# A change to a kernel

A Trainium2 kernel in raw Bass. Each change is traced through the code before it is run; then its result is given, and at the end why.

## The inputs

From the reference program:

~~~python
D_MODEL = 1024
BATCH = 1
SEQ = 256
DEPTH = 2
HEAD_DIM = 64
ROPE_DIM = HEAD_DIM // 4
ROPE_THETA = 500000.0
NORM_EPS = 1e-6
Q_BLOCK = 128
SCALE = HEAD_DIM ** -0.5
NEG = -1e30
FORCE = 1e9
NSA_HEADS = 5
CMP_BLOCK = 32
CMP_STRIDE = 16
CMP_HIDDEN = 128
SLC_BLOCK = 64
SLC_TOPN = 16
WIN = 512
DSA_HEADS = 5
IDX_HEADS = 8
IDX_DIM = 32
IDX_ROPE_DIM = IDX_DIM // 4
DSA_TOPK_MAX = 256
DIL_PAIRS = ((128, 1), (512, 4), (2048, 16))
DIL_HEADS_PER_GROUP = 2
DIL_HEADS = len(DIL_PAIRS) * DIL_HEADS_PER_GROUP
DIL_KEYS = DIL_PAIRS[0][0] // DIL_PAIRS[0][1] + 1
D_MIX = (NSA_HEADS + DSA_HEADS + DIL_HEADS) * HEAD_DIM
D_FF = 2816
CONV_WIDTH = 3
IN_SPLITS = (
    NSA_HEADS * HEAD_DIM,
    HEAD_DIM, HEAD_DIM,
    HEAD_DIM, HEAD_DIM,
    HEAD_DIM, HEAD_DIM,
    3 * NSA_HEADS,
    DSA_HEADS * HEAD_DIM, HEAD_DIM, HEAD_DIM,
    IDX_HEADS * IDX_DIM, IDX_DIM, IDX_HEADS,
    DIL_HEADS * HEAD_DIM, DIL_HEADS * HEAD_DIM, DIL_HEADS * HEAD_DIM,
)
DEPTH_2 = 1
def setup_inputs(seed=0):
    out = dict(first_inputs(seed))
    for name, value in second_inputs(seed + 1).items():
        if name != "x":
            out[name + "_2"] = value
    return out
def setup_inputs(seed=0):
    import zlib
    import numpy as np
    out = dict(_drawn_inputs(seed))
    spreads = {}
    factors = {'cmp_pos': 4.847,
     'conv_b': 3.905,
     'lru_b_a_2': 64.0,
     'lru_b_x_2': 52.181,
     'hgrn_norm_2': 3.982,
     'lru_conv_b_2': 4.097}
    for name, (base, spread) in spreads.items():
        noise = np.random.default_rng([zlib.crc32(name.encode()), seed]).standard_normal(out[name].shape)
        drawn = base * np.exp(spread * noise) if base else spread * noise
        out[name] = jnp.asarray(drawn.astype(out[name].dtype))
    for name, factor in factors.items():
        out[name] = (out[name] * factor).astype(out[name].dtype)
    return out
~~~

## The kernel

This version passes the check below. Parts that the changes do not touch are left out, as marked.

~~~python
from contextlib import ExitStack
from itertools import zip_longest
import numpy as np
import concourse.bass as bass
from concourse import mybir
F32 = mybir.dt.float32
F32R = mybir.dt.float32r
BF16 = mybir.dt.bfloat16
ALU = mybir.AluOpType
ACT = mybir.ActivationFunctionType
AX = mybir.AxisListType
D = 1024
L = 256
# ... lines 14 to 30 left out
def second_layout():
    at, n = {}, 0
    for name, w in (("lp", 8), ("lcw", 8), ("lcb", 2), ("psc", 2),
# ... lines 34 to 105 left out
    def wait_ge(self, sem, value):
        if self.seen.get(sem.name, 0) < value:
            self.e.wait_ge(sem, value)
            self.seen[sem.name] = value
# ... lines 110 to 114 left out
def program(nc, wst, prm, msk, prm2, gains, lvl, xt, x, out):
    ctx = ExitStack()
    with ctx:
# ... lines 118 to 132 left out
        hb2 = sb("hb2", [128, 8, 2, L], F32R)
        hh, hl = hb2[:, :, 0, :], hb2[:, :, 1, :]
# ... lines 135 to 145 left out
        E = sb("E", [128, 4, 512])
# ... lines 147 to 154 left out
        PB = [ctx.enter_context(nc.psum_tensor(f"pb{i}", [128, 512], F32)) for i in range(8)]
# ... lines 156 to 183 left out
        norm_of = {n: nscr[i % 2] for i, n in enumerate(
            [("n1", 0), ("n2", 0), ("n1", 1), ("n2", 1), "final", ("mp", 2), "post1", ("lp", 2), "post2"])}
# ... lines 186 to 203 left out
        hidden = E[:, 3, 0:256]
# ... lines 205 to 212 left out
        ks, qs = (E[:, i, :].rearrange("p (f q) -> p f q", f=2) for i in range(2))
        dd = [E[:, 2 + i, :].rearrange("p (f q) -> p f q", f=2) for i in range(2)]
# ... lines 215 to 223 left out
        ua, uu = (E[:, i, :].rearrange("p (f q) -> p f q", f=2) for i in range(2))
# ... lines 225 to 246 left out
        def merged_at(b):
            if b >= 2:
                return hh[:, 2 * b:2 * b + 2, :], hl[:, 2 * b:2 * b + 2, :]
            return (mg[:, 0, :, :], mg[:, 1, :, :]) if b else (gh[:, 0, :, :], gl[:, 0, :, :])
        def mixed_at(b):
            if b < 2:
                return gh[:, b, :, :], gl[:, b, :, :]
            return hh[:, 2 * b:2 * b + 2, :], hl[:, 2 * b:2 * b + 2, :]
# ... lines 255 to 273 left out
        (hi, squares, diag, hh_done, proj0, qk_a, gate_exp, relu, tanh_h, exped, pt_a, last_v, ce_turned, mix_hh, act,
         ff_low, ff_cc, ff_tanh, gh_done, gated, normed_a, sums_hi, tokens_hi) = act_all = signals(
            SQ, "hi squares diag hh_done proj0 qk_a gate_exp relu tanh_h exped pt_a last_v ce_turned mix_hh act "
                "ff_low ff_cc ff_tanh gh_done gated normed_a sums_hi tokens_hi")
        (lo_v, x_new, mean_sq, hl_done, proj1, roped, qk_v, zeroed, pos_done, scored, cmp_v, maxed, normed, selected,
         mix_hl, pt_v, dve, ff_sum, ff_conv, ff_glu, gl_done, level_w, picked, b_used, divisor, sums_lo, tokens_sum, tokens_lo,
         total) = dve_all = signals(
            VQ, "lo_v x_new mean_sq hl_done proj1 roped qk_v zeroed pos_done scored cmp_v maxed normed selected "
                "mix_hl pt_v dve ff_sum ff_conv ff_glu gl_done level_w picked b_used divisor sums_lo tokens_sum "
# ... lines 283 to 319 left out
        ups = [tile_at[2, "up", j, 0] for j in range(16)]
# ... lines 321 to 323 left out
        def split_slot(m):
            if m in ups:
                return nth[ups[ups.index(m) % 2]] % SPL
            if m == downs[15]:
                return split_slot(ups[14])
# ... lines 329 to 331 left out
        def slot_before(m):
            if m in ups[2:]:
                return ups[ups.index(m) - 2]
            if m == downs[15]:
                return ups[14]
# ... lines 337 to 396 left out
        def weights_at(j):
            i = 2 * (j // 2 % 3) + j % 2
            return E[:, i, :] if i < 4 else XN[:, 0, 512 * (i - 4):512 * (i - 4) + 512]
# ... lines 400 to 405 left out
            on_act = k == NS and (j % 2 or len(hs) == 1 and t == 0) or k == DI and t == 1 and j % 2
            return normed_a if on_act else normed
        def third(i):
            return (2 * THIRD - 2 + i, 0, 0), (2 * THIRD - 2 + i, 1, 1), (2 * THIRD + i, 0, 2)
        def segments(j):
            k, t, hs = jobs[j]
            return [(q, h) for h in hs for q in ((SL, WI) if k == NS else (k,))]
        def columns(j):
            return [segment(q, h, jobs[j][1])[0] for q, h in segments(j)]
        OUTB = {(0, 0): 4, (1, 0): 5, (0, 1): 0, (1, 1): 1}
        DOWNB = {(t, n): 4 + 2 * t + n for t in range(2) for n in range(2)}
        LAST_DOWN = (10, 10, 15)
        TURNB = {"n1": ((2, 3), (4, 5)), "n2": ((2, 3), (6, 7)), "mp": ((2, 3), (0, 1)), "lp": ((2, 3), (4, 5))}
        def squared(n, t, h):
            if n[0] == "mp":
                return E[:, 2 + t, :] if h else XN[:, 1, 512 * t:512 * t + 512]
            if n[0] == "lp":
                return E[:, 2 + t, :] if h else rl[:, t, :]
            return XN[:, t, 512 * h:512 * h + 512]
        def stream_ready(n, t, h):
            name, l = n
            if name == "n2":
                return x_new[("out", l), t, h]
            if name == "lp":
                return x_new["post1", t, h]
            return x_new[("down", l - 1), t, h] if l else (s_x, 16)
        def last_down(l, t, n):
# ... lines 433 to 439 stand in the diff
            x1, x2 = view[:, :, :, 0:r2], view[:, :, :, r2:2 * r2]
            tb = [w[:, 0:n].rearrange("p (t h r) -> p t h r", t=2, r=r2) for w in room]
            def tab(name):
                return par(name).rearrange("p (t r) -> p t r", t=2).unsqueeze(2).broadcast_to([128, 2, nh, r2])
            e.tensor_tensor(tb[0], x1, tab(cos), ALU.mult)
            e.tensor_tensor(tb[1], x2, tab(sin), ALU.mult)
            e.tensor_tensor(tb[2], x2, tab(cos), ALU.mult)
            e.tensor_tensor(tb[3], x1, tab(sin), ALU.mult).then_inc(*step())
            q.wait_ge(*q.prev)
            e.tensor_tensor(x1, tb[0], tb[1], ALU.subtract)
            e.tensor_tensor(x2, tb[2], tb[3], ALU.add).then_inc(*done)
        def tensor_program(e):
            q = TQ
            free = [None] * 8
            def bank_free(b):
                if free[b] is not None:
                    q.wait_ge(*free[b])
            def weights_ready(m):
                q.wait_ge(*hi[m])
                for low in lows(m):
                    q.wait_ge(*low)
            def keep_warm(bank, *widths):
                q.wait_ge(*dve["warm"])
                bank_free(bank)
                for w in widths:
                    mm = e.matmul(PB[bank][:, 0:w], PT[:, 1, 0:128], PT[:, 1, 0:w], start=True, stop=True)
                mm.then_inc(*warm_mm())
            def cleared(*banks):
                q.wait_ge(*zero_g["sums"])
                for b in banks:
                    bank_free(b)
                    e.matmul(PB[b][:, :], PT[:, 1, 0:128], PT[:, 1, :], start=True, stop=False)
            def turn_half(n, h, *ts):
                for t in ts:
                    q.wait_ge(*stream_ready(n, t, h))
                    for i in range(4):
                        b = TURNB[n[0]][h][i // 2]
                        if t == 0 and i % 2 == 0:
                            bank_free(b)
# ... lines 479 to 481 left out
                        if t and i % 2:
                            mm.then_inc(*turned(n, 2 * h + i // 2))
                            free[b] = hl_done[n, k]
            def tokens_half(m, t, bank, k0, first, last, ready, high_first=None, between=None,
                            source=lambda k: (hh[:, k, :], hl[:, k, :]), ks=(0, 1, 2, 3)):
                wh, wl = (w.rearrange("p (k c) -> p k c", k=4) for w in parts(m))
                s, o = slice(t * 128, t * 128 + 128), PB[bank][:, :]
                weights_ready(m)
                if first:
                    bank_free(bank)
                for k in ks:
                    high, low = source(k0 + k)
                    if not high_first:
                        q.wait_ge(*ready[k0 + k])
# ... lines 496 to 498 left out
                    mm = e.matmul(o, high[:, s], wl[:, k, :], start=False, stop=False)
# ... lines 500 to 503 left out
                for k in range(4) if high_first else ():
                    q.wait_ge(*ready[k0 + k])
# ... lines 506 to 508 left out
            def very_first(m, banks, ready):
                wh, wl = (w.rearrange("p (k c) -> p k c", k=4) for w in parts(m))
                for pair in range(2):
                    for t in range(2):
                        s, o = slice(128 * t, 128 * t + 128), PB[banks[t]][:, :]
                        bank_free(banks[t])
                        for k in (2 * pair, 2 * pair + 1):
                            q.wait_ge(*(hi[m] if k == 3 else hi["quarter", k]))
                            q.wait_ge(*ready[k])
                            e.matmul(o, hh[:, k, s], wh[:, k, :], start=k == 0, stop=False)
                            e.matmul(o, hl[:, k, s], wh[:, k, :], start=False, stop=False)
                for t in range(2):
                    s, o = slice(128 * t, 128 * t + 128), PB[banks[t]][:, :]
                    for k in range(4):
                        q.wait_ge(*(lo_v[m] if k == 3 else lo_v["quarter", k]))
                        mm = e.matmul(o, hh[:, k, s], wl[:, k, :], start=False, stop=False)
                    mm.then_inc(*(used(m) if t else half_used(m)))
            def weights_high_first(m, banks, k0, pieces, ready):
                wh, wl = (w.rearrange("p (k c) -> p k c", k=4) for w in parts(m))
                for t in range(2):
                    s, o = slice(128 * t, 128 * t + 128), PB[banks[t]][:, :]
                    for k in range(4):
                        q.wait_ge(*pieces[k // 2])
                        q.wait_ge(*ready[k0 + k])
                        e.matmul(o, hh[:, k0 + k, s], wh[:, k, :], start=False, stop=False)
                        e.matmul(o, hl[:, k0 + k, s], wh[:, k, :], start=False, stop=False)
                q.wait_ge(*lo_of(m)[m])
                for t in range(2):
                    s, o = slice(128 * t, 128 * t + 128), PB[banks[t]][:, :]
                    for k in range(4):
                        mm = e.matmul(o, hh[:, k0 + k, s], wl[:, k, :], start=False, stop=k == 3)
                    mm.then_inc(*(used(m) if t else half_used(m)))
            def by_tokens(m, banks, k0, first, last, ready, **source):
                for t in range(2):
                    tokens_half(m, t, banks[t], k0, first, last, ready, **source)
            def features(m, bank, j, k0, k1, ready):
                wh, wl = (w.rearrange("p (k c) -> p k c", k=8) for w in parts(m))
                if k0 == 0 and j == 0:
                    weights_ready(m)
                    bank_free(bank)
                o = PB[bank][:, j * L:j * L + L]
                s = slice(j * 128, j * 128 + 128)
                for k in range(k0, k1):
                    q.wait_ge(*ready[k])
                    e.matmul(o, wh[:, k, s], hh[:, k, :], start=k == 0, stop=False)
                    e.matmul(o, wh[:, k, s], hl[:, k, :], start=False, stop=False)
                    mm = e.matmul(o, wl[:, k, s], hh[:, k, :], start=False, stop=k == 7)
                if k1 == 8:
                    mm.then_inc(*(used(m) if j else half_used(m)))
            def features_high_first(m, bank, ready, high):
                wh, wl = (w.rearrange("p (k c) -> p k c", k=8) for w in parts(m))
                weights_ready(m)
                bank_free(bank)
                o = PB[bank][:, 0:L]
                for k in range(8):
                    q.wait_ge(*high[k // 2])
                    e.matmul(o, wh[:, k, 0:128], hh[:, k, :], start=k == 0, stop=False)
                    e.matmul(o, wl[:, k, 0:128], hh[:, k, :], start=False, stop=False)
                for k in range(8):
                    q.wait_ge(*ready[k])
                    mm = e.matmul(o, wh[:, k, 0:128], hl[:, k, :], start=False, stop=k == 7)
                mm.then_inc(*half_used(m))
            def by_features(m, bank, ready):
                for j in range(2):
                    features(m, bank, j, 0, 8, ready)
            def wide_features(m, bank, j, k0, k1, ready):
                wh, wl = (w.rearrange("p (k c) -> p k c", k=8) for w in parts(m))
                if k0 == 0:
                    if j == 0:
                        weights_ready(m)
                    bank_free(bank)
                s = slice(j * 128, j * 128 + 128)
                both, high = PB[bank][:, :], PB[bank][:, 0:L]
                for k in range(k0, min(k1, 7)):
                    q.wait_ge(*ready[k])
                    e.matmul(both, wh[:, k, s], hb2[:, k, :, :].rearrange("p i q -> p (i q)"), start=k == 0, stop=False)
                    e.matmul(high, wl[:, k, s], hh[:, k, :], start=False, stop=False)
                if k1 == 8:
                    q.wait_ge(*ready[7])
                    e.matmul(high, wl[:, 7, s], hh[:, 7, :], start=False, stop=False)
                    mm = e.matmul(both, wh[:, 7, s], hb2[:, 7, :, :].rearrange("p i q -> p (i q)"), start=False, stop=True)
                    mm.then_inc(*(used(m) if j else half_used(m)))
            def wide_by_k(m, banks, ready, high):
                behind = 2
                wh, wl = (w.rearrange("p (k c) -> p k c", k=8) for w in parts(m))
                blocks = [(slice(j * 128, j * 128 + 128), PB[banks[j]]) for j in range(2)]
                weights_ready(m)
                for i in range(8 + behind):
                    if i < 8:
                        q.wait_ge(*high[i])
                        for s, b in blocks:
                            e.matmul(b[:, 0:L], wl[:, i, s], hh[:, i, :], start=False, stop=False)
                    k = i - behind
                    if k >= 0:
                        q.wait_ge(*ready[k])
                        for j, (s, b) in enumerate(blocks):
                            mm = e.matmul(b[:, :], wh[:, k, s], hb2[:, k, :, :].rearrange("p i q -> p (i q)"), start=False,
                                          stop=k == 7)
                            if k == 7:
                                mm.then_inc(*(used(m) if j else half_used(m)))
            def wide(m, banks, ready):
                wh, wl = (w.rearrange("p (k c) -> p k c", k=8) for w in parts(m))
                blocks = [(slice(j * 128, j * 128 + 128), PB[banks[j]]) for j in range(2)]
                q.wait_ge(*hi[m])
                for (s, b), bank in zip(blocks, banks):
                    bank_free(bank)
                    for k in range(7):
                        q.wait_ge(*ready[k])
                        e.matmul(b[:, :], wh[:, k, s], hb2[:, k, :, :].rearrange("p i q -> p (i q)"), start=k == 0, stop=False)
                q.wait_ge(*ready[7])
                q.wait_ge(*lo_of(m)[m])
                for s, b in blocks:
                    for k in range(8):
                        e.matmul(b[:, 0:L], wl[:, k, s], hh[:, k, :], start=False, stop=False)
# ... lines 623 to 641 stand in the diff
                wh, wl = (w.rearrange("p (k c) -> p k c", k=4) for w in parts(m))
                sh, sl = (w.rearrange("p (k c) -> p k c", k=3) for w in sums_parts(j))
                ah, al = (g[:, j % 2, :, :].rearrange("p f (t q) -> p t f q", t=2) for g in (gh, gl))
                th_, tl_ = (g[j % 2].rearrange("p (i q) -> p i q", i=4) for g in (tokens_high, tokens_low))
                pair = {1: (ah[:, 0, 0, :], al[:, 0, 0, :], wh[:, 0, :], wl[:, 0, :]),
                        2: (ah[:, 0, 1, :], al[:, 0, 1, :], wh[:, 1, :], wl[:, 1, :]),
                        4: (ah[:, 1, 1, :], al[:, 1, 1, :], wh[:, 2, :], wl[:, 2, :]),
                        3: (th_[:, 3, :], tl_[:, 3, :], wh[:, 3, :], wl[:, 3, :]),
                        5: (th_[:, 1, :], tl_[:, 1, :], sh[:, 0, :], sl[:, 0, :]),
                        6: (th_[:, 2, :], tl_[:, 2, :], sh[:, 1, :], sl[:, 1, :]),
                        7: (th_[:, 0, :], tl_[:, 0, :], sh[:, 2, :], sl[:, 2, :])}
                for n in names:
                    if n in (1, 2, 4):
                        weights_ready(m)
                        q.wait_ge(*gl_done[m])
                    else:
                        q.wait_ge(*tokens_lo[j])
                    if n in (5, 6):
                        q.wait_ge(*sums_lo[j])
                    if n == 7:
                        q.wait_ge(*sums_lo_g[j])
                    if j == 15 and n in (4, 3):
                        q.wait_ge(*right_lo_g[15])
                    b = PRODUCTB[n]
                    if j == 0:
                        bank_free(b)
                    o, (high, low, w_high, w_low) = PB[b][:, :], pair[n]
# ... lines 669 to 675 left out
            def down(m, j, last):
                wh, wl = (w.rearrange("p (k c) -> p k c", k=2) for w in parts(m))
                weights_ready(m)
                q.wait_ge(*gl_done[m])
                if j == 0:
                    for b in range(4, 8):
                        bank_free(b)
                for t in range(2):
                    s = slice(128 * t, 128 * t + 128)
                    for k in range(2):
                        ah, al = gh[:, j % 2, k, s], gl[:, j % 2, k, s]
                        for n in range(2):
# ... lines 688 to 690 left out
                            e.matmul(o, ah, wl[:, k, c], start=False, stop=False)
                            mm = e.matmul(o, al, wh[:, k, c], start=False, stop=last and k == 1)
                    mm.then_inc(*(used(m) if t else half_used(m)))
            def down_quarter(l, t, n):
                j = LAST_DOWN[l]
                m = tile_at[l, "down", j, 0]
                wh, wl = (w.rearrange("p (k c) -> p k c", k=2) for w in parts(m))
# ... lines 698 to 700 left out
                for k in range(2):
                    e.matmul(o, gh[:, j % 2, k, s], wh[:, k, c], start=False, stop=False)
                    e.matmul(o, gh[:, j % 2, k, s], wl[:, k, c], start=False, stop=False)
                    mm = e.matmul(o, gl[:, j % 2, k, s], wh[:, k, c], start=False, stop=k == 1)
                mm.then_inc(*(used(m) if t and n else half_used(m, t, n)))
                if l < 2:
                    free[DOWNB[t, n]] = x_new[("down", l), t, n]
            def spread_scales(n, bank):
                l = n[1]
                q.wait_ge(*ones_set[min(l, 1)])
                bank_free(bank)
# ... lines 712 to 715 left out
                free[bank] = dve[l, "spread"]
            def layer(l):
# ... lines 718 to 720 left out
                def project(b, k, banks):
                    by_tokens(tile_at[l, "in", b, k], banks, 4 * k, k == 0, k == 1, n1)
                    if k:
                        free[banks[0]], free[banks[1]] = proj(l, b, 0), proj(l, b, 1)
# ... lines 725 to 727 left out
                def transposed(first, last):
                    q.wait_ge(s_ident, 16)
                    for n in range(first, last + 1):
                        b = PAIRB[n]
                        bank_free(b)
# ... lines 733 to 736 left out
                        free[b] = qk(l, n)
                def indexer(t):
# ... lines 739 to 741 left out
                    for h in range(4):
                        bank_free(4 + h)
# ... lines 744 to 749 left out
                    for h in range(4):
                        free[4 + h] = relu[l, t, h]
                def compress():
                    q.wait_ge(*pos_done[l])
                    q.wait_ge(*zeroed["PT"])
                    bank_free(4)
# ... lines 756 to 770 left out
                else:
# ... lines 772 to 774 left out
                    free[0], free[1] = proj(l, 0, 0), proj(l, 0, 1)
# ... lines 776 to 804 left out
                for j in range(11):
# ... lines 806 to 809 left out
                    free[0], free[1], free[2], free[3] = (ff_sum[l, j, i] for i in range(4))
# ... lines 811 to 815 left out
            def attention(l, transposed, evicted):
                n1 = [hl_done[("n1", l), k] for k in range(8)]
                mix = [mix_hl[l, k // 2] for k in range(8)]
                def part(b, k, t, ks=(0, 1, 2, 3)):
                    tokens_half(tile_at[l, "in", b, k], t, 6 + t, 4 * k, k == 0, k == 1, n1, ks=ks)
                    if k and ks[-1] == 3:
                        free[6 + t] = proj(l, b, t)
# ... lines 823 to 848 left out
                def scores(p):
                    js = halves_of(p)
                    q.wait_ge(s_msk, 16)
                    for j in js:
# ... lines 853 to 859 left out
                        bank_free(j % 2)
# ... lines 861 to 872 left out
                    for j in js:
                        free[j % 2] = exped[l, j]
                def turned(p):
                    for j in halves_of(p):
                        b, n = 2 + j % 2, len(segments(j)) * (jobs[j][1] + 1) * 128
                        q.wait_ge(*norm_done(j)[l, j])
                        bank_free(b)
# ... lines 880 to 882 left out
                        free[b] = pt_done(j)[l, j]
# ... lines 884 to 897 left out
                def values(p, *banks):
# ... lines 899 to 901 left out
                    for b in banks:
                        bank_free(b)
# ... lines 904 to 917 left out
                def keys_and_values():
# ... lines 919 to 923 left out
                    free[4] = cmp_v[l, "vbd"]
                def compressed_scores():
# ... lines 926 to 928 left out
                    bank_free(5)
# ... lines 930 to 934 left out
                    free[5] = cmp_v[l, "scores"]
                def compressed_turned():
                    q.wait_ge(*cmp_v[l, "softmax"])
                    bank_free(5)
# ... lines 939 to 941 left out
                    free[5] = ce_turned[l]
                def last_values():
# ... lines 944 to 946 left out
                    bank_free(7)
                    for k in range(8):
                        q.wait_ge(*n1[k])
                        for low in ((True, False) if k else (False, True)):
                            if low:
                                e.matmul(PB[7][0:64, 0:256], w[:, k, 0, :], hl[:, k, :], start=False, stop=False)
                            else:
                                mm = e.matmul(PB[7][:, 0:256], w[:, k, :, :].rearrange("p i c -> p (i c)"), hh[:, k, :],
                                              start=k == 0, stop=k == 7)
                    mm.then_inc(*used(m))
                def last_values_turned():
# ... lines 958 to 963 left out
                    free[7] = dve[l, "last values"]
# ... lines 965 to 1009 left out
                free[4], free[5] = mix_hl[l, 0], mix_hl[l, 1]
# ... lines 1011 to 1026 left out
                free[4], free[5], free[6], free[7] = (mix_hl[l, b] for b in range(4))
# ... lines 1028 to 1032 left out
                for b, bank in OUTB.items():
                    free[bank] = x_new[("out", l), b[0], b[1]]
                turn_half(("n2", l), 1, 0)
            def second_block():
# ... lines 1037 to 1042 left out
                for h in range(2):
                    for i in range(2):
                        free[TURNB["mp"][h][i]] = dve["scaled", 2 * h + i]
# ... lines 1046 to 1048 left out
                free[4], free[5] = dve["tokens", 0], dve["tokens", 1]
# ... lines 1050 to 1052 left out
                free[6] = dve["log f"]
                q.wait_ge(s_prm2, 16)
                def proj(j, bank, drained):
                    by_features(tile_at[2, "in", j, 0], bank, mp)
                    free[bank] = drained
                def level_products(i):
# ... lines 1059 to 1061 left out
                    bank_free(b)
# ... lines 1063 to 1069 left out
                    free[b] = picked[i, 1]
                def products(i):
# ... lines 1072 to 1074 left out
                    for f in range(2):
                        b = 4 + 2 * (i % 2) + f
                        bank_free(b)
# ... lines 1078 to 1082 left out
                        free[b] = picked[i, f]
                def chunks_between():
                    q.wait_ge(*level_w["between"])
                    for f in range(2):
                        bank_free(4 + f)
                        e.matmul(PB[4 + f][:, 0:256].rearrange("p (h q) -> p h q", h=2), W[1][:, f, 0:128],
                                 Z[0][:, :, f, 128:256], start=True, stop=True).then_inc(*mm_small("between", f))
                        free[4 + f] = act["between", f]
                def scan_values():
                    for t in range(2):
# ... lines 1093 to 1095 left out
                        bank_free(4 + t)
# ... lines 1097 to 1104 left out
                        free[4 + t] = dve["scan out", t]
                def scan_turned():
                    q.wait_ge(*dve["scan gated"])
                    bank_free(6)
# ... lines 1109 to 1114 left out
                    free[6] = gl_done["y", 3]
# ... lines 1116 to 1123 left out
                for i, name in enumerate(("wa", "wx")):
                    wm = par2(name).rearrange("p (f c) -> p f c", f=2)
                    q.wait_ge(*dve["lru conv"])
                    bank_free(6 + i)
# ... lines 1128 to 1130 left out
                    free[6 + i] = act[name]
# ... lines 1132 to 1134 left out
                def pool_mixed():
                    pw = par2("pw").rearrange("p (f c) -> p f c", f=2)
                    q.wait_ge(*dve["pool diff"])
                    bank_free(6)
# ... lines 1139 to 1141 left out
                    free[6] = act["pool out"]
                def gate(n, qq):
# ... lines 1144 to 1146 left out
                    if c:
                        for t in range(2):
                            free[banks[t]] = gated[n, half, t]
                def branch(n, half):
                    m = branch_tile(n, half)
                    c = 0 if n else 1024 * half
                    wh, wl = (w[:, c:c + 1024].rearrange("p (k c) -> p k c", k=2) for w in parts(m))
                    weights_ready(m)
                    q.wait_ge(*gl_done["y", n])
                    for t in range(2):
                        b, s = branch_bank(n, half, t), slice(128 * t, 128 * t + 128)
                        bank_free(b)
                        for kk in range(2):
                            e.matmul(PB[b][:, :], gh[:, n % 2, kk, s], wh[:, kk, :], start=kk == 0, stop=False)
                            e.matmul(PB[b][:, :], gh[:, n % 2, kk, s], wl[:, kk, :], start=False, stop=False)
# ... lines 1162 to 1164 left out
                        free[b] = b_used[n, half, t]
                def merged_turned(half):
                    for t in range(2):
                        q.wait_ge(*b_used[3, half, t, "sum"])
                        for i in range(4):
                            b, c = MERGEB[half][i // 2], 512 * half + 128 * i
                            if t == 0 and i % 2 == 0:
                                bank_free(b)
                            mm = e.transpose(PB[b][:, i % 2 * L + 128 * t:i % 2 * L + 128 * t + 128], MT[:, t, c:c + 128], ident)
                            if t and i % 2:
                                mm.then_inc(*mm_small("merged", 2 * half + i // 2))
                                free[b] = b_used["merged", 2 * half + i // 2]
                for n in range(4):
                    for half in range(2):
                        for qq in gates_of(n == 0, half):
                            gate(n, qq)
                            if n == 0 and qq == 0:
                                pool_mixed()
                            if deep:
                                step = deep.pop(0)
                                if step:
                                    step()
                            if n == 3 and qq == 2:
                                merged_turned(0)
                        branch(n, half)
                merged = [b_used["merged", k // 2] for k in range(8)]
                for k in range(2):
                    for n in range(2):
                        by_tokens(tile_at[2, "out", n, k], (4 + n, 6 + n), 4 * k, k == 0, k == 1, merged,
                                  source=lambda f: tuple(v[:, f % 2, :] for v in merged_at(f // 2)))
                        if k == n == 0:
                            merged_turned(1)
                for (t, n), b in DOWNB.items():
                    free[b] = b_used["post1", t, n]
                lp = [hl_done[("lp", 2), k] for k in range(8)]
                turn_half(("lp", 2), 0, 0)
                turn_half(("lp", 2), 1, 0)
                cleared(0, 1)
                turn_half(("lp", 2), 0, 1)
                turn_half(("lp", 2), 1, 1)
                wide_by_k(ups[0], (0, 1), lp, [hh_done[("lp", 2), "column", k] for k in range(8)])
# ... lines 1206 to 1217 stand in the diff
            layer(0)
            layer(1)
            second_block()
        def scalar_program(e):
            q = SQ
            def split(m):
                if m is None:
                    return
                w = plan[m][5]
                q.wait_ge(*landed(m))
                if slot_before(m) is not None:
                    q.wait_ge(*used[slot_before(m)])
                if is_last(m):
                    e.activation(stacked(m)[:, :, 0, :], raw[:, m % RAW, 0:w].rearrange("p (k c) -> p k c", k=8),
                                 ACT.Copy).then_inc(*hi(m))
                elif in_halves(m):
                    for c, done in ((0, hi("half", m)), (CH // 2, hi(m))):
                        s = slice(c, c + CH // 2)
                        e.activation(whi[:, split_slot(m), s], raw[:, m % RAW, s], ACT.Copy).then_inc(*done)
                else:
                    e.activation(parts(m)[0][:, 0:w], raw[:, m % RAW, 0:w], ACT.Copy).then_inc(*hi(m))
            def ahead(*tile):
                split(two_on(*tile))
            def square(n, t, h):
                q.wait_ge(*stream_ready(n, t, h))
                e.activation(squared(n, t, h), X[:, t, 512 * h:512 * h + 512], ACT.Square, scale=1.0 / 32,
                             accum_out=norm_of[n][:, 2 * t + h:2 * t + h + 1]).then_inc(*squares(n, t, h))
# ... lines 1245 to 1247 left out
            def high_half(n, h, gain):
                q.wait_ge(s_prm, 16)
                for b in (2 * h, 2 * h + 1):
                    q.wait_ge(*turned[n, b])
                    for i in range(2):
                        k = 2 * b + i
                        a = e.activation(hh[:, k, :], PB[TURNB[n[0]][h][b % 2]][:, i * L:i * L + L], ACT.Copy,
                                         scale=gain[:, k:k + 1])
                        if n[0] == "lp":
                            a.then_inc(*hh_done(n, "column", k))
                    if n[0] != "lp":
# ... lines 1259 to 1265 left out
            def layer(l):
# ... lines 1267 to 1280 left out
                def indexer(t):
                    n = 128 * (t + 1)
                    q.wait_ge(*mm_idx[l, t])
                    for h in range(4):
# ... lines 1285 to 1288 left out
                        e.activation(rl[:, h % 2, 0:2 * n], PB[4 + h][:, 0:2 * n], ACT.Relu,
                                     scale=0.0625).then_inc(*relu(l, t, h))
                def high_laid(b):
                    q.wait_ge(s_first, 16)
                    q.wait_ge(s_xt[b // 2], 16)
                    for k in (2 * b, 2 * b + 1):
                        a = e.activation(hh[:, k, :], scaled[:, k, :], ACT.Copy, scale=par("n10")[:, k:k + 1])
# ... lines 1296 to 1359 left out
                for j in range(11):
                    ahead(l, "up", j, 0)
                    for i in range(2):
# ... lines 1363 to 1365 left out
                        e.activation(ua[:, i, :], PB[i][:, L:2 * L], ACT.Copy).then_inc(*ff_low(l, j, i))
# ... lines 1367 to 1369 left out
                    q.wait_ge(*ff_sum[l, j, "scaled"])
# ... lines 1371 to 1374 left out
                    if j:
                        q.wait_ge(*ff_glu[l, j - 1])
                    for i in range(2):
                        q.wait_ge(*(used if i else half_used)[tile_at[l, "up", 11 + j, 0]])
                        e.activation(uu[:, i, :], PB[2 + i][:, L:2 * L], ACT.Copy).then_inc(*ff_low(l, j, 2 + i))
# ... lines 1380 to 1383 left out
                    q.wait_ge(*ff_glu[l, j])
# ... lines 1385 to 1494 left out
            def post_square(n, t, c, done):
                q.wait_ge(*done(t, c))
                e.activation(E[:, 2 * t + c, :], PB[DOWNB[t, c]][:, :], ACT.Square, scale=1.0 / 32,
# ... lines 1498 to 1502 left out
            def second_block():
# ... lines 1504 to 1512 left out
                for b in range(4):
                    q.wait_ge(*dve["scaled", b])
                    q.wait_ge(*used[tile_at[2, "tok", 0, b // 2]])
                    e.activation(hh[:, 2 * b:2 * b + 2, :], scaled[:, 2 * b:2 * b + 2, :], ACT.Copy).then_inc(*hh_done("in", b))
# ... lines 1517 to 1662 left out
                            for t in range(2) if qq % 2 else ():
                                q.wait_ge(*(used if t else half_used)[tile_at[2, "gate", k, qq]])
                                if n >= 2:
                                    q.wait_ge(*(b_used[0, qq // 2, t] if n == 2 else b_used[1, qq // 2, t, "sum"]))
                                e.activation(GT[:, n % 2, t, 512 * (qq // 2):512 * (qq // 2) + 512],
                                             PB[gate_bank(n, qq // 2, t)][:, :], ACT.Tanh,
                                             scale=0.5).then_inc(*gated(n, qq // 2, t))
                            if gates_first:
                                going = next(deep, "end") != "end"
                        if n:
                            ahead(2, "branch", k, half)
                        if n == 1 and half:
                            q.wait_ge(*dve["lru out"])
                            keep_y(2, th[:, :, :])
                ahead(2, "out", 0, 0)
                merged_high(1)
                ahead(2, "out", 1, 0)
                ahead(2, "out", 0, 1)
                summed_by = lambda t, n: (used if t else half_used)[tile_at[2, "out", n, 1]]
                post_square("post1", 0, 0, summed_by)
                post_square("post1", 1, 0, summed_by)
                ahead(2, "out", 1, 1)
                post_square("post1", 0, 1, summed_by)
                post_square("post1", 1, 1, summed_by)
                n = ("lp", 2)
                high_half(n, 0, par2("lp"))
                high_half(n, 1, par2("lp"))
# ... lines 1690 to 1699 stand in the diff
                    e.activation(parts(downs[j])[0], raw[:, downs[j] % RAW, :], ACT.Copy).then_inc(*hi(downs[j]))
                def sums_high(j):
                    q.wait_ge(*summed_w[j])
                    q.wait_ge(*(used[downs[13]] if j == 15 else used[downs[j - 1]] if j else used[last_out]))
                    e.activation(sums_parts(j)[0], sums_at[j % 2], ACT.Copy).then_inc(*sums_hi(j))
                def features_high(j):
                    q.wait_ge(*ff_glu[2, j])
                    if j >= 2:
                        q.wait_ge(*used[downs[j - 2]])
                    e.activation(gh[:, j % 2, :, :], (cc, th)[j % 2][:, :, :], ACT.Copy).then_inc(*gh_done(downs[j]))
                    q.wait_ge(*tokens_sum[j])
                    e.activation(tokens_high[j % 2], token_sums, ACT.Copy).then_inc(*tokens_hi(j))
                quarters_high(0)
                square_half(n, 0)
                square_half(n, 1)
                for j in range(16):
                    if j > 1:
                        quarters_high(j - 1)
                    evict(j, 0)
                    if j:
                        features_high(j - 1)
                    if j == 15:
                        quarters_high(15)
                    if j:
                        sums_high(j - 1)
                    evict(j, 1)
                    if j < 14:
                        split(ups[j + 2])
# ... lines 1728 to 1734 stand in the diff
                    e.activation((E[:, 2, :], E[:, 3, :], rl[:, 0, :], rl[:, 1, :])[i], total_at[t, c], ACT.Square, scale=1.0 / 32,
                                 accum_out=norm_of["post2"][:, 2 * t + c:2 * t + c + 1]).then_inc(*squares("post2", t, c))
            q.wait_ge(*dve["half"])
            e.activation(nscr[1], half, ACT.Copy).then_inc(*act("first"))
            layer(0)
            layer(1)
            second_block()
        def vector_program(e):
            q = VQ
            def split(m):
                if m is None or on_pool(m):
                    return
                w = plan[m][5]
                q.wait_ge(*hi[m])
                if slot_before(m) is not None:
                    q.wait_ge(*used[slot_before(m)])
                s = slice(CH // 2 if low_shared(m) else 0, w)
                high, low = parts(m)
                e.tensor_tensor(low[:, s], raw[:, m % RAW, s], high[:, s].bitcast(F32), ALU.subtract).then_inc(*lo_v(m))
            def ahead(*tile):
                split(two_on(*tile))
            def mean(n, t):
                z = norm_of[n]
                e.scalar_tensor_tensor(z[:, 4 + t:5 + t], z[:, 2 * t:2 * t + 1], 1e-6, z[:, 2 * t + 1:2 * t + 2], ALU.add,
                                       ALU.add).then_inc(*mean_sq(n, t))
            def means(n):
# ... lines 1761 to 1764 left out
            def low_part(n, b, gain):
                q.wait_ge(*(hh_done[n, "column", 2 * b + 1] if n[0] == "lp" else hh_done[n, b]))
                for i in range(2):
                    k = 2 * b + i
                    e.scalar_tensor_tensor(hl[:, k, :], PB[TURNB[n[0]][b // 2][b % 2]][:, i * L:i * L + L], gain[:, k:k + 1],
                                           hh[:, k, :].bitcast(F32), ALU.mult, ALU.subtract).then_inc(*hl_done(n, k))
# ... lines 1771 to 1773 left out
            def summed(l, j, i, dst):
                if l < 2:
                    q.wait_ge(*ff_low[l, j, i])
                    e.tensor_tensor(dst, PB[i][:, 0:L], dst, ALU.add).then_inc(*ff_sum(l, j, i))
                    return
                q.wait_ge(*(used if i else half_used)[tile_at[l, "up", j, 0]])
                e.tensor_reduce(dst, PB[2 * (j % 2) + i][:, :].rearrange("p (h q) -> p q h", h=2), AX.X,
                                ALU.add).then_inc(*ff_sum(l, j, i))
# ... lines 1782 to 1819 left out
            def layer(l):
# ... lines 1821 to 1872 left out
                def low_laid(b):
                    q.wait_ge(*hh_done[n1, b])
                    for k in (2 * b, 2 * b + 1):
                        e.scalar_tensor_tensor(hl[:, k, :], scaled[:, k, :], par("n10")[:, k:k + 1],
                                               hh[:, k, :].bitcast(F32), ALU.mult, ALU.subtract).then_inc(*hl_done(n1, k))
# ... lines 1878 to 1932 left out
                e.memset(E[:, 0:2, 0:272], 0.0).then_inc(*dve(l, "E zero"))
                if l:
                    transposed(2)
                for c in range(2):
                    s = QT[64 * c:64 * c + 64, KCV, :]
                    q.wait_ge(*dve[l, "E zero"])
                    q.wait_ge(*qk_v[l, 2])
                    e.tensor_copy(E[0:64, c, 0:L], s)
                    v = e.tensor_copy(E[64:128, c, 0:L - 1], s[:, 1:L])
                v.then_inc(*dve(l, "E keys"))
                def positions():
                    q.wait_ge(*dve[l, "E keys"])
                    for c in range(2):
                        o = PT[:, c, 0:256].rearrange("p (j n) -> p j n", j=16)
                        for hf in range(2):
                            sap = E[:, c, 16 * hf:16 * hf + 256].rearrange("p (n j i) -> p i j n", n=16, j=8, i=2)[:, 0, :, :]
# ... lines 1949 to 2079 left out
                for j in range(11):
# ... lines 2081 to 2088 left out
                    e.tensor_tensor(ua, ua, spread_r.unsqueeze(1).broadcast_to([128, 2, L]),
                                    ALU.mult).then_inc(*ff_sum(l, j, "scaled"))
# ... lines 2091 to 2107 left out
                    e.scalar_tensor_tensor(th[:, :, :], th[:, :, :], 0.5, uu, ALU.mult, ALU.mult).then_inc(*ff_glu(l, j))
# ... lines 2109 to 2209 left out
            def second_block():
# ... lines 2211 to 2234 left out
                for t in range(2):
                    q.wait_ge(*mean_sq[n, t])
                    q.wait_ge(*dve["weighted", t])
                    e.scalar_tensor_tensor(zf[:, 4 + t:5 + t], z[:, 4 + t:5 + t], 1e-6, zf[:, 4 + t:5 + t], ALU.mult,
                                           ALU.add).then_inc(*mean_sq("both", t))
# ... lines 2240 to 2253 left out
                for b in range(4):
                    q.wait_ge(*dve["scaled", b])
                    q.wait_ge(*hh_done["in", b])
                    for k in (2 * b, 2 * b + 1):
                        e.tensor_tensor(hl[:, k, :], scaled[:, k, :], hh[:, k, :].bitcast(F32),
# ... lines 2259 to 2501 left out
                post_gain("post1", 1, 0, 32)
                for t in range(2):
                    q.wait_ge(*squares["post1", t, 1])
                    mean("post1", t)
                    post_gain("post1", t, 1, 32)
                    post_add("post1", t)
                n = ("lp", 2)
                low_half(n, 0, par2("lp"))
                low_half(n, 1, par2("lp"))
                ahead(2, "out", 1, 1)
                zl = norm_of[n]
                def input_scale():
                    means(n)
                    for t in range(2):
                        q.wait_ge(*mean_sq[n, t])
                        v = e.scalar_tensor_tensor(zl[:, 6 + t:7 + t], zl[:, 4 + t:5 + t], 1e-6, zl[:, 4 + t:5 + t],
                                                   ALU.mult, ALU.mult)
                    v.then_inc(*dve("lp"))
                def sums_low(j):
                    q.wait_ge(*sums_hi[j])
                    high, low = sums_parts(j)
                    e.tensor_tensor(low[:, 0:1024], sums_at[j % 2][:, 0:1024], high[:, 0:1024].bitcast(F32),
                                    ALU.subtract).then_inc(*sums_lo(j))
                def hidden_and_sums(j):
                    z = (cc, th)[j % 2][:, :, :]
                    for i in range(2):
# ... lines 2528 to 2536 stand in the diff
                        q.wait_ge(*tokens_lo[j - 1])
                    q.wait_ge(*ff_glu[2, j])
                    e.tensor_tensor(ts[:, 0:2, :], g[:, 0:2, :], g[:, 1:4:2, :], ALU.subtract).then_inc(*dve())
                    q.wait_ge(*q.prev)
                    e.tensor_tensor(ts[:, 2, :], ts[:, 0, :], g[:, 3, :], ALU.add).then_inc(*dve())
                    q.wait_ge(*q.prev)
                    e.tensor_tensor(ts[:, 3, :], ts[:, 2, :], g[:, 2, :], ALU.subtract).then_inc(*tokens_sum(j))
                def features_low(j):
                    m = downs[j]
                    q.wait_ge(*gh_done[m])
                    e.tensor_tensor(gl[:, j % 2, :, :], (cc, th)[j % 2][:, :, :], gh[:, j % 2, :, :].bitcast(F32),
                                    ALU.subtract).then_inc(*gl_done(m))
                    q.wait_ge(*tokens_hi[j])
                    e.tensor_tensor(tokens_low[j % 2], token_sums, tokens_high[j % 2].bitcast(F32),
                                    ALU.subtract).then_inc(*tokens_lo(j))
                split(downs[0])
                for j in range(16):
                    if j == 1:
                        input_scale()
                    if 0 < j < 15:
                        split(ups[j + 1])
                    if j > 1:
                        split(downs[j - 1])
                    if j:
                        features_low(j - 1)
                    if j == 15:
# ... lines 2563 to 2571 left out
                one, up, upper, side = E[:, 0, :], sums_at[0][:, 512:1024], sums_at[0][:, 1024:1536], E[:, 1, :]
# ... lines 2573 to 2588 left out
                for t in (1, 0):
# ... lines 2590 to 2593 left out
                    q.wait_ge(*dve["lp"])
# ... lines 2595 to 2611 left out
        def pool_program(e):
# ... lines 2613 to 2690 left out
            q.wait_ge(*ff_glu[1, 6])
# ... lines 2692 to 2695 left out
            for t in range(2):
                q.wait_ge(*mean_sq["both", t])
# ... lines 2698 to 2891 left out
def lay_second(inputs):
# ... lines 2893 to 2898 left out
    put("lp", g["norm_mlp_pre"].reshape(8, 128).T)
# ... lines 2900 to 2939 left out
~~~

## The check

Each version is built for the chip and then run in the instruction-level simulator with its race detector on. The run must end, and the outputs must be finite and agree with the reference within bounds. A version can fail by a data race, a semaphore race, a deadlock, NaN or inf, wrong values, a read of memory that it has not written, or a refusal by the build. The simulator fills memory that was never written with NaN and refuses most reads of bytes that still belong to an earlier tile.

## Change 1, to the kernel above

~~~diff
--- before.py
+++ after.py
@@ -433,7 +433,9 @@
             m = tile_at[l, "down", LAST_DOWN[l], 0]
             return used[m] if t and n else half_used[m, t, n]
         def up_bank(j, i):
-            return (0, 1)[i] if j == 0 else (2, 0)[i] if j == 1 else 0
+            return i if j == 0 else 0
+        def up_half(j, i):
+            return PB[up_bank(j, i)][:, L * i:L * i + L] if j else PB[up_bank(j, i)][:, :]
         def rope(e, q, room, step, done, c0, nh, hd, r2, cos, sin):
             n = 2 * nh * r2
             view = P[:, :, c0:c0 + nh * hd].rearrange("p t (h d) -> p t h d", d=hd)
@@ -623,19 +625,18 @@
                 for j, (s, b) in enumerate(blocks):
                     mm = e.matmul(b[:, :], wh[:, 7, s], hb2[:, 7, :, :].rearrange("p i q -> p (i q)"), start=False, stop=True)
                     mm.then_inc(*(used(m) if j else half_used(m)))
-            def wide_block(m, i, bank, ready):
+            def narrow_block(j, i):
+                m = ups[j]
                 wh, wl = (w.rearrange("p (k c) -> p k c", k=8) for w in parts(m))
-                s, b = slice(128 * i, 128 * i + 128), PB[bank]
+                s, b = slice(128 * i, 128 * i + 128), up_half(j, i)
                 q.wait_ge(*hi[m])
-                bank_free(bank)
-                for k in range(7):
-                    q.wait_ge(*ready[k])
-                    e.matmul(b[:, :], wh[:, k, s], hb2[:, k, :, :].rearrange("p i q -> p (i q)"), start=k == 0, stop=False)
-                q.wait_ge(*ready[7])
+                q.wait_ge(*ff_low[2, j - 1, i])
+                for k in range(8):
+                    e.matmul(b, wh[:, k, s], hh[:, k, :], start=k == 0, stop=False)
+                    e.matmul(b, wh[:, k, s], hl[:, k, :], start=False, stop=False)
                 q.wait_ge(*lo_of(m)[m])
                 for k in range(8):
-                    e.matmul(b[:, 0:L], wl[:, k, s], hh[:, k, :], start=False, stop=False)
-                mm = e.matmul(b[:, :], wh[:, 7, s], hb2[:, 7, :, :].rearrange("p i q -> p (i q)"), start=False, stop=True)
+                    mm = e.matmul(b, wl[:, k, s], hh[:, k, :], start=False, stop=k == 7)
                 mm.then_inc(*(used(m) if i else half_used(m)))
             def quarter_products(j, *names):
                 m = downs[j]
@@ -1206,12 +1207,10 @@
                 for i in range(2):
                     free[up_bank(0, i)] = ff_low[2, 0, i]
                 for j in range(1, 16):
-                    wide_block(ups[j], 0, up_bank(j, 0), lp)
-                    free[up_bank(j, 0)] = ff_low[2, j, 0]
+                    narrow_block(j, 0)
                     if j > 1:
                         quarter_products(j - 2, 3, 5, 6, 7)
-                    wide_block(ups[j], 1, up_bank(j, 1), lp)
-                    free[up_bank(j, 1)] = ff_low[2, j, 1]
+                    narrow_block(j, 1)
                     quarter_products(j - 1, 1, 2, 4)
                 quarter_products(14, 3, 5, 6, 7)
                 quarter_products(15, 1, 2, 4, 6, 7, 5, 3)
@@ -1690,10 +1689,11 @@
                 def evict(j, i):
                     q.wait_ge(*(used if i or not j else half_used)[ups[j]])
                     if j > 1:
-                        q.wait_ge(*ff_sum[2, j - 2])
+                        q.wait_ge(*ff_glu[2, j - 2])
                     elif j:
                         q.wait_ge(*squares[("lp", 2), 1, 1])
-                    e.activation(E[:, 2 * (j % 2) + i, :], PB[up_bank(j, i)][:, :], ACT.Copy).then_inc(*ff_low(2, j, i))
+                    e.activation(E[:, 2 * (j % 2) + i, 0:L if j else 2 * L], up_half(j, i),
+                                 ACT.Relu if j else ACT.Copy).then_inc(*ff_low(2, j, i))
                 def quarters_high(j):
                     q.wait_ge(*summed_w[j])
                     q.wait_ge(*used[slot_before(downs[j])])
@@ -1728,7 +1728,7 @@
                 sums_high(15)
                 features_high(15)
                 q.wait_ge(*product[1])
-                q.wait_ge(*ff_sum[2, 15])
+                q.wait_ge(*ff_glu[2, 15])
                 e.activation(E[:, 0, :], PB[PRODUCTB[1]][:, :], ACT.Copy).then_inc(*act("first product"))
                 for i, (t, c) in enumerate(((0, 0), (1, 0), (1, 1), (0, 1))):
                     q.wait_ge(*total[t, c])
@@ -2528,9 +2528,12 @@
                         q.wait_ge(*ff_low[2, j, i])
                     b = 2 * (j % 2)
                     both = E[:, b:b + 2, :].rearrange("p f (h q) -> p f h q", h=2)
-                    e.tensor_tensor(z, both[:, :, 0, :], both[:, :, 1, :], ALU.add).then_inc(*ff_sum(2, j))
-                    q.wait_ge(*ff_sum[2, j])
-                    e.scalar_tensor_tensor(z, z, 0.0, z, ALU.max, ALU.mult).then_inc(*ff_glu(2, j))
+                    if j:
+                        e.tensor_tensor(z, both[:, :, 0, :], both[:, :, 0, :], ALU.mult).then_inc(*ff_glu(2, j))
+                    else:
+                        e.tensor_tensor(z, both[:, :, 0, :], both[:, :, 1, :], ALU.add).then_inc(*ff_sum(2, j))
+                        q.wait_ge(*ff_sum[2, j])
+                        e.scalar_tensor_tensor(z, z, 0.0, z, ALU.max, ALU.mult).then_inc(*ff_glu(2, j))
                     g = z.rearrange("p f (t q) -> p (f t) q", t=2)
                     ts = token_sums.rearrange("p (i q) -> p i q", i=4)
                     if j:
~~~

### Trace

1. The hunks.
- H1: `up_bank` becomes `i if j == 0 else 0`. The new `up_half(j, i)` is `PB[0][:, 256*i:256*i+256]` for j ≥ 1 and the whole bank for j = 0.
- H2: `wide_block` becomes `narrow_block`. It issues 24 matmuls of 256 columns into `up_half`. It drops `bank_free(bank)` and the `ready[k]` waits and adds `q.wait_ge(*ff_low[2, j - 1, i])`.
- H3: the TensorE loop calls `narrow_block` and no longer sets `free[up_bank(j, i)]` for j ≥ 1.
- H4: `evict` waits on `ff_glu[2, j - 2]` instead of `ff_sum[2, j - 2]`, reads `up_half`, and applies `Relu` for j ≥ 1.
- H5: the copy into `E[:, 0, :]` waits on `ff_glu[2, 15]`.
- H6: VectorE squares `both[:, :, 0, :]` for j ≥ 1, and `ff_sum(2, j)` is raised only for j = 0.

2. H1, banks and columns. With L = 256, j = 0 uses banks 0 and 1 whole, which matches `wide_by_k(ups[0], (0, 1), ...)`. For j = 1 to 15, block 0 takes bank 0 columns 0:256 and block 1 takes bank 0 columns 256:512, both on 128 partitions. Before the change j = 1 used banks 2 and 0, and j ≥ 2 used bank 0 twice in turn, separated by `bank_free`.

3. H2, shapes and flags. `wh[:, k, s]` is 128 columns wide, `hh[:, k, :]` and `hl[:, k, :]` are [128, 256], and the output is [128, 256] fp32 inside one bank. The sum is wh·hh + wh·hl + wl·hh over k = 0 to 7, the three terms of the old block. The Trainium skill ("PSUM — Partial Sum Buffer") states that a first matmul clears the written-bits of the whole bank but not its data. It also states that matmuls complete in program order. Block (j, 0) has issued its `stop=k == 7` matmul before (j, 1) starts, so no open group loses its bits, and columns 0:256 keep their data.

4. H2, the dropped `ready[k]` waits. These were `lp[k] = hl_done[("lp", 2), k]`. `wide_by_k` runs earlier on the same queue and waits on `ready[k]` for k = 0 to 7 and `high[i]` for i = 0 to 7. Those waits cover `hh` and `hl`.

5. H2 and H3, the old guard on bank 0. For j ≥ 2, `wide_block(ups[j], 1, 0, lp)` began with `bank_free(0)`, and `free[0]` had just been set to `ff_low[2, j, 0]`. TensorE could not write bank 0 until ScalarE's read for (j, 0) was complete. That wait leaves with the removed lines. The new wait names trip j − 1 only.

6. Trip j = 1 by hand.
- `narrow_block(1, 0)` waits on `hi[ups[1]]` and `ff_low[2, 0, 0]`, the finished copy out of bank 0, so its writes follow that read. It raises `half_used(ups[1])`.
- ScalarE `evict(1, 0)` waits on `half_used[ups[1]]`, since `i or not j` is false. It also waits on `squares[("lp", 2), 1, 1]`, then reads `PB[0][:, 0:256]`.
- `if j > 1` skips `quarter_products`, so `narrow_block(1, 1)` follows at once. Its waits are `hi[ups[1]]`, already met, `ff_low[2, 0, 1]` and `lo_of(m)[m]`.

Does any of these imply `ff_low[2, 1, 0]`? ScalarE raises `ff_low(2, 0, 1)` in `evict(0, 1)`, which comes before `evict(1, 0)` in its loop. `hi(ups[1])` was needed by block (1, 0), so it precedes `evict(1, 0)` too, and so does the low part. None of the three follows that read. TensorE's 24 writes to `PB[0][:, 256:512]` and ScalarE's read of `PB[0][:, 0:256]` are both released by the end of block (1, 0), and nothing orders them against each other.

7. Is the overlap harmless because the columns differ? The same page of the Trainium skill states that two engines on one bank and quadrant collide even at disjoint columns, with wrong data for the reader, and that PSUM must be guarded by bank, not by address. Both accesses cover all four quadrants of bank 0. This is a PSUM bank conflict, first at j = 1.

8. Middle and last trips. For j ≥ 2, `quarter_products(j - 2, 3, 5, 6, 7)` stands between the blocks. At j = 8 it waits on `tokens_lo[6]`, `sums_lo[6]` and `sums_lo_g[6]`. `tokens_lo[6]` follows `tokens_hi(6)`, raised in `features_high(6)` during ScalarE trip 7. `sums_lo[6]` follows `sums_hi(6)`, also trip 7. Neither lies after `evict(8, 0)`. The lines that raise `sums_lo_g` are left out. The reverse pair is open as well: `narrow_block(9, 0)` waits on `ff_low[2, 8, 0]`, while `evict(8, 1)` reads columns 256:512. Between them `quarter_products(7, 1, 2, 4)` waits on `gl_done[downs[7]]`, which follows `features_high(7)`, issued before `evict(8, 1)`. At j = 15, `narrow_block(15, 1)` waits on `ff_low[2, 14, 1]` and is not tied to `evict(15, 0)` by any printed line. The j = 1 finding needs none of the unseen lines.

9. Same bytes. Block (j, i) for j ≥ 2 overwrites the half that `evict(j - 1, i)` read, and `ff_low[2, j - 1, i]` is exactly that read. The read after the write is covered by `half_used` or `used`. Byte-level ordering holds, so only the bank-level fault stands.

10. H4, the SBUF side. `evict(j, i)` writes `E[:, 2*(j % 2) + i, 0:256]`, and `0:L if j else 2 * L` parses as the slice 0:256 or 0:512. The last reader of that row pair is trip j − 2 on VectorE. For j = 2 the reader is the add that raises `ff_sum(2, 0)`, and `ff_glu(2, 0)` comes after the wait on it. For j ≥ 3 the reader is the multiply that raises `ff_glu(2, j - 2)`. The wait is sufficient in both cases. ScalarE reading PSUM and writing fp32 to SBUF is legal.

11. H5. `E[:, 0, :]` was last read by trip 14's multiply. `ff_glu[2, 15]` is a count on the VectorE queue raised by a later instruction of that queue, which is strict FIFO, and ScalarE also waited on `ff_glu[2, 14]` in `features_high(14)`. The overwrite follows the read.

12. H6. `both[:, :, 0, :]` is columns 0:256 of rows b and b + 1, written by `evict(j, 0)` and `evict(j, 1)` and awaited through `ff_low[2, j, i]`. Columns 256:512 are no longer read for j ≥ 1. relu(z)·relu(z) equals max(z, 0)·z, so the values agree. Both inputs start at partition 0. The printed waits on `ff_sum[2, ...]` now name j = 0 only, because `summed` is not called in the printed second block. Whether left-out lines still name `ff_sum[2, j]` cannot be seen. The write to `z` replaces the add at the same position and follows `ff_low[2, j, 1]`. That comes after ScalarE's `features_high(j - 2)` and, through the wait on `ff_glu[2, j - 1]` in `features_high(j - 1)`, after VectorE's own `features_low(j - 2)`, so `z`'s readers are ahead of it.

13. Deadlock. `ff_low[2, j - 1, i]` is an earlier signal than the old `bank_free` target for bank 0. `ff_glu[2, j - 2]` depends only on evictions of trip j − 2. No cycle appears.

14. Weighing. Values, shapes, accumulation bits and the `E` rows close. The missing order between `narrow_block(1, 1)` writing bank 0 and `evict(1, 0)` reading bank 0 is in the code on every schedule, and it repeats on later trips. Wrong values would only follow from it. The forecast is a data race reported as a PSUM bank conflict on bank 0 at j = 1.

Verdict before the run: it fails with a data race (chance of passing: 7 in 100).

### Result

The version failed with a data race.

~~~text
PsumBankConflict: PSUM bank conflict (core 0): Activation READ(pb0) and the earlier PE WRITE(pb0) both use PSUM bank 0, partitions 0-31, and nothing orders them: the earlier instruction is PE instruction #4472 and engine Activation is only synchronized with PE instructions through #4452.
Prior Instruction I-5311 :  PE Matmult out=[dt.float32@pb0_set+256:[[512, 128], [1, 256]]] in=[dt.float32r@hb2_set+1536:[[4096, 128], [1, 256]], dt.float32r@wlo_set+4992:[[6144, 128], [1, 128]]] start_tensor_calc=False stop_tensor_calc=False tile_size=(128, 128) tile_position=(0, 0) 
Current Instruction I-7800 : ACT Activation wait:S[squares]>=27 out=[dt.float32@E_set+1024:[[2048, 128], [1, 256]]] in=[dt.float32@pb0_set:[[512, 128], [1, 256]], 0, 1, 0] func=ActivationFunctionType.Relu  update:S[ff_low]++1
~~~

## Trying a fix

Steps 6 and 7 found this: PE #4472 is the k = 3 low matmul of `narrow_block(1, 1)`, 20 matmuls after #4452, which ends block (1, 0); I-7800 is `evict(1, 0)`. TensorE must wait for the latest eviction from bank 0, also for step 8's reverse pair.

~~~diff
--- before.py
+++ after.py
@@ -631,5 +631,5 @@
                 s, b = slice(128 * i, 128 * i + 128), up_half(j, i)
                 q.wait_ge(*hi[m])
-                q.wait_ge(*ff_low[2, j - 1, i])
+                bank_free(up_bank(j, i))
                 for k in range(8):
                     e.matmul(b, wh[:, k, s], hh[:, k, :], start=k == 0, stop=False)
@@ -1209,7 +1209,9 @@
                 for j in range(1, 16):
                     narrow_block(j, 0)
+                    free[up_bank(j, 0)] = ff_low[2, j, 0]
                     if j > 1:
                         quarter_products(j - 2, 3, 5, 6, 7)
                     narrow_block(j, 1)
+                    free[up_bank(j, 1)] = ff_low[2, j, 1]
                     quarter_products(j - 1, 1, 2, 4)
                 quarter_products(14, 3, 5, 6, 7)
~~~

Every block now waits for the previous read of bank 0: (1, 0) on `ff_low[2, 0, 0]`, (j, 1) on `ff_low[2, j, 0]`, and later (j, 0) on `ff_low[2, j - 1, 1]`. Each eviction needs only finished blocks and earlier work, so no cycle appears in the printed lines. For j at least 2 this is the order of the passing version. The remaining risk is a later fault around `ff_glu` or left-out readers of `E`. Chance of passing: 88 in 100.

The patched version passed the check.

The run confirms that waiting for the last read of bank 0 cures the fault; the patched version was not run on a chip. Halves, `Relu` and the narrow matmuls stay. Given up, against the failed version, is overlap between each block after (1, 0) and the preceding read of bank 0. The cause's "TensorE must wait" is too strong for j = 1, where the kernel before the change used bank 2 for block 0. The later pairs of step 8 were never reported, so their repair was not tested alone.

## Why change 1 failed

The deciding rule comes from the Trainium skill ("PSUM — Partial Sum Buffer"): PSUM is guarded by bank and quadrant, not by address. Before the change, `(2, 0)[i] if j == 1` put the write of block (1, 1) and the read of `evict(1, 0)` in different banks. The change put both in bank 0 with nothing to order them. From j = 2 on, `bank_free(bank)` with `free[up_bank(j, i)] = ff_low[2, j, i]` ordered each block after the previous read. On a chip, an overlap would raise `PSUM_COLLISION` and give wrong reads even at disjoint columns (not run).

The trace in hindsight. Steps 6 and 7 decided it. Step 13 is false at two points. The first is that `ff_low[2, j - 1, i]` "is an earlier signal than the old `bank_free` target". For block (1, 1) the old target was `ff_low[2, 0, 0]`, and the new `ff_low[2, 0, 1]` is later; no cycle results. The second is that `ff_glu[2, j - 2]` depends "only on evictions of trip j − 2": it also stands behind earlier work on VectorE's queue, such as the wait on `tokens_lo[j - 4]` in trip j − 3 for j at least 4. That closes no cycle either, since the patched version keeps this wait and ran to the end. Step 8 left `sums_lo_g` to unseen lines; the patched version orders its pairs whatever those lines hold. Step 12's doubt about unseen uses of `ff_sum[2, j]` is settled, since the patched version keeps that hunk and passed.

To carry over. When a change packs two matmul outputs into column halves of one PSUM bank and replaces a per-bank wait with a per-half wait, check each TensorE block against every ScalarE or VectorE access to either half. Disjoint columns in the same bank and quadrant still need an order.
